# Spreading Vector-engine side work over more weight sub-steps in the second layer: rotary angles, rotation of the shared key part, last merged chunk, output-projection residuals

A Trainium2 kernel in raw Bass, reviewed for correctness before it was run.

## The reference

~~~python
import jax, jax.numpy as jnp
from jax import lax
import numpy as np
D_MODEL = 2048
BATCH = 1
SEQ = 256
DEPTH = 1
CHUNK = 64
D_MIX = D_MODEL
D_LRU = D_MIX // 2
D_POOL = D_MIX - D_LRU
LRU_HEADS = 16
LRU_HEAD_DIM = D_LRU // LRU_HEADS
CONV_WIDTH = 4
LRU_C = 8.0
POOL_WINDOWS = (2, 4, 8, 16)
POOL_GROUPS = len(POOL_WINDOWS)
POOL_GROUP_DIM = D_POOL // POOL_GROUPS
D_FF = ((8 * D_MODEL + 3 * 256 - 1) // (3 * 256)) * 256
N_MOD = 6
EPS = 1e-6
def rmsnorm(x, g):
    xf = x.astype(jnp.float32)
    y = xf * lax.rsqrt(jnp.mean(xf * xf, axis=-1, keepdims=True) + EPS)
    return (y * g.astype(jnp.float32)).astype(x.dtype)
def modulate(h, shift, scale):
    return h * (1 + scale[:, None, :]) + shift[:, None, :]
def causal_dwconv(x, w, b):
    y = lax.conv_general_dilated(
        x, w[:, None, :].astype(x.dtype), window_strides=(1,),
        padding=[(CONV_WIDTH - 1, 0)],
        dimension_numbers=("NWC", "WIO", "NWC"),
        feature_group_count=x.shape[-1])
    return y + b.astype(x.dtype)
def rg_lru(x, w_a, b_a, w_i, b_i, lam):
    bsz, seq, _ = x.shape
    xf = x.astype(jnp.float32)
    xh = xf.reshape(bsz, seq, LRU_HEADS, LRU_HEAD_DIM)
    r = jax.nn.sigmoid(jnp.einsum("bshi,hij->bshj", xh, w_a.astype(jnp.float32)).reshape(bsz, seq, D_LRU)
                       + b_a.astype(jnp.float32))
    i = jax.nn.sigmoid(jnp.einsum("bshi,hij->bshj", xh, w_i.astype(jnp.float32)).reshape(bsz, seq, D_LRU)
                       + b_i.astype(jnp.float32))
    log_a = LRU_C * r * jax.nn.log_sigmoid(lam.astype(jnp.float32))
    a = jnp.exp(log_a)
    mult = jnp.sqrt(-jnp.expm1(2.0 * log_a))
    u = mult * (i * xf)
    def combine(left, right):
        a1, b1 = left
        a2, b2 = right
        return a1 * a2, a2 * b1 + b2
    _, h = lax.associative_scan(combine, (a, u), axis=1)
    return h
def pool_mixer(x, w_pool, ls_pool):
    bsz, seq, _ = x.shape
    xf = x.astype(jnp.float32)
    cs0 = jnp.concatenate([jnp.zeros((bsz, 1, D_POOL), jnp.float32), jnp.cumsum(xf, axis=1)], axis=1)
    pos1 = jnp.arange(1, seq + 1, dtype=jnp.float32)
    outs = []
    for g, w in enumerate(POOL_WINDOWS):
        sl = slice(g * POOL_GROUP_DIM, (g + 1) * POOL_GROUP_DIM)
        c0 = cs0[..., sl]
        upper = c0[:, 1:]
        lower = jnp.concatenate([jnp.zeros((bsz, w - 1, POOL_GROUP_DIM), jnp.float32),
                                 c0[:, :seq - w + 1]], axis=1)
        count = jnp.minimum(pos1, float(w))[None, :, None]
        outs.append((upper - lower) / count - xf[..., sl])
    pooled = jnp.stack(outs, axis=2)
    y = jnp.einsum("bsgc,gcd->bsgd", pooled, w_pool.astype(jnp.float32)) * ls_pool.astype(jnp.float32)
    return y.reshape(bsz, seq, D_POOL)
def first_inputs(seed: int = 0) -> dict:
    key = jax.random.key(seed)
    ks = jax.random.split(key, 24)
    f32 = jnp.float32
    nrm = lambda k, shape, s: jax.random.normal(k, shape, f32) * s
    a0 = jax.random.uniform(ks[12], (DEPTH, D_LRU), f32, 0.9, 0.999)
    s0 = a0 ** (1.0 / LRU_C)
    lam = jnp.log(s0) - jnp.log1p(-s0)
    return {
        "x": nrm(ks[0], (BATCH, SEQ, D_MODEL), 1.0),
        "c": nrm(ks[1], (BATCH, D_MODEL), 1.0),
        "w_ada": nrm(ks[2], (DEPTH, D_MODEL, N_MOD * D_MODEL), 0.5 * D_MODEL ** -0.5),
        "b_ada": nrm(ks[3], (DEPTH, N_MOD * D_MODEL), 0.02),
        "g_norm_mix": 1.0 + nrm(ks[4], (DEPTH, D_MODEL), 0.05),
        "w_in": nrm(ks[5], (DEPTH, D_MODEL, 2 * D_LRU + D_POOL), D_MODEL ** -0.5),
        "w_conv": nrm(ks[6], (DEPTH, CONV_WIDTH, D_LRU), CONV_WIDTH ** -0.5),
        "b_conv": nrm(ks[7], (DEPTH, D_LRU), 0.02),
        "w_rg_a": nrm(ks[8], (DEPTH, LRU_HEADS, LRU_HEAD_DIM, LRU_HEAD_DIM), LRU_HEAD_DIM ** -0.5),
        "b_rg_a": nrm(ks[9], (DEPTH, D_LRU), 0.02),
        "w_rg_i": nrm(ks[10], (DEPTH, LRU_HEADS, LRU_HEAD_DIM, LRU_HEAD_DIM), LRU_HEAD_DIM ** -0.5),
        "b_rg_i": nrm(ks[11], (DEPTH, D_LRU), 0.02),
        "lru_lambda": lam,
        "w_pool": nrm(ks[13], (DEPTH, POOL_GROUPS, POOL_GROUP_DIM, POOL_GROUP_DIM), POOL_GROUP_DIM ** -0.5),
        "ls_pool": 1.0 + nrm(ks[14], (DEPTH, POOL_GROUPS, POOL_GROUP_DIM), 0.1),
        "w_out": nrm(ks[15], (DEPTH, D_MIX, D_MODEL), D_MIX ** -0.5),
        "g_norm_ffn": 1.0 + nrm(ks[16], (DEPTH, D_MODEL), 0.05),
        "w_ffn_gate": nrm(ks[17], (DEPTH, D_MODEL, D_FF), D_MODEL ** -0.5),
        "w_ffn_up": nrm(ks[18], (DEPTH, D_MODEL, D_FF), D_MODEL ** -0.5),
        "w_ffn_down": nrm(ks[19], (DEPTH, D_FF, D_MODEL), D_FF ** -0.5),
        "g_norm_final": 1.0 + nrm(ks[20], (D_MODEL,), 0.05),
    }
def first_block(x, c, w_ada, b_ada, g_norm_mix, w_in, w_conv, b_conv, w_rg_a, b_rg_a,
              w_rg_i, b_rg_i, lru_lambda, w_pool, ls_pool, w_out, g_norm_ffn,
              w_ffn_gate, w_ffn_up, w_ffn_down, g_norm_final):
    dt = x.dtype
    c_act = jax.nn.silu(c)
    for l in range(DEPTH):
        mod = c_act @ w_ada[l] + b_ada[l]
        sh1, sc1, gt1, sh2, sc2, gt2 = jnp.split(mod, N_MOD, axis=-1)
        h = modulate(rmsnorm(x, g_norm_mix[l]), sh1, sc1)
        proj = h @ w_in[l]
        xr = proj[..., :D_LRU]
        gr = proj[..., D_LRU:2 * D_LRU]
        xp = proj[..., 2 * D_LRU:]
        xr = causal_dwconv(xr, w_conv[l], b_conv[l])
        hr = rg_lru(xr, w_rg_a[l], b_rg_a[l], w_rg_i[l], b_rg_i[l], lru_lambda[l])
        y_lru = (hr * jax.nn.gelu(gr.astype(jnp.float32))).astype(dt)
        y_pool = pool_mixer(xp, w_pool[l], ls_pool[l]).astype(dt)
        y = jnp.concatenate([y_lru, y_pool], axis=-1) @ w_out[l]
        x = x + gt1[:, None, :] * y
        h = modulate(rmsnorm(x, g_norm_ffn[l]), sh2, sc2)
        f = (jax.nn.silu(h @ w_ffn_gate[l]) * (h @ w_ffn_up[l])) @ w_ffn_down[l]
        x = x + gt2[:, None, :] * f
    return rmsnorm(x, g_norm_final)
N_HEADS_MLA = 8
Q_LORA_RANK = 512
KV_LORA_RANK = 512
QK_NOPE_DIM = 128
QK_ROPE_DIM = 64
QK_HEAD_DIM = QK_NOPE_DIM + QK_ROPE_DIM
V_HEAD_DIM = 128
MLA_WIDTH = N_HEADS_MLA * V_HEAD_DIM
N_HEADS_SB = 8
SB_HEAD_DIM = 128
SB_WIDTH = N_HEADS_SB * SB_HEAD_DIM
D_FF_2 = -(-8 * D_MODEL // (3 * 256)) * 256
D_IN = Q_LORA_RANK + KV_LORA_RANK + QK_ROPE_DIM + 3 * SB_WIDTH + 2 * D_MODEL
Q_BLOCK = 128
ROPE_THETA = 10000.0
def _rms(x, g):
    xf = x.astype(jnp.float32)
    y = xf * lax.rsqrt(jnp.mean(xf * xf, axis=-1, keepdims=True) + EPS)
    return (y * g.astype(jnp.float32)).astype(x.dtype)
def _rope(x, pos):
    half = x.shape[-1] // 2
    freqs = ROPE_THETA ** (-jnp.arange(half, dtype=jnp.float32) / half)
    ang = pos.astype(jnp.float32)[..., None] * freqs
    cos = jnp.cos(ang)[:, :, None, :]
    sin = jnp.sin(ang)[:, :, None, :]
    xf = x.astype(jnp.float32)
    x1, x2 = xf[..., :half], xf[..., half:]
    return jnp.concatenate([x1 * cos - x2 * sin, x1 * sin + x2 * cos], axis=-1).astype(x.dtype)
def _mla_attention(q, k, v):
    S = q.shape[2]
    scale = QK_HEAD_DIM ** -0.5
    outs = []
    for i in range(S // Q_BLOCK):
        end = (i + 1) * Q_BLOCK
        qb = q[:, :, i * Q_BLOCK:end]
        s = jnp.einsum('bhqd,bhkd->bhqk', qb, k[:, :, :end]).astype(jnp.float32) * scale
        qi = i * Q_BLOCK + jnp.arange(Q_BLOCK)
        ki = jnp.arange(end)
        s = jnp.where(ki[None, :] <= qi[:, None], s, -jnp.inf)
        p = jax.nn.softmax(s, axis=-1).astype(v.dtype)
        outs.append(jnp.einsum('bhqk,bhkd->bhqd', p, v[:, :, :end]))
    return jnp.concatenate(outs, axis=2)
def _stick_breaking(q, k, v):
    S = q.shape[2]
    scale = SB_HEAD_DIM ** -0.5
    outs = []
    for i in range(S // Q_BLOCK):
        end = (i + 1) * Q_BLOCK
        qb = q[:, :, i * Q_BLOCK:end]
        z = jnp.einsum('bhqd,bhkd->bhqk', qb, k[:, :, :end]).astype(jnp.float32) * scale
        qi = i * Q_BLOCK + jnp.arange(Q_BLOCK)
        ki = jnp.arange(end)
        mask = ki[None, :] < qi[:, None]
        log_beta = jax.nn.log_sigmoid(z)
        log_one_minus = jnp.where(mask, jax.nn.log_sigmoid(-z), 0.0)
        tail = lax.cumsum(log_one_minus, axis=3, reverse=True) - log_one_minus
        a = jnp.where(mask, jnp.exp(log_beta + tail), 0.0).astype(v.dtype)
        outs.append(jnp.einsum('bhqk,bhkd->bhqd', a, v[:, :, :end]))
    return jnp.concatenate(outs, axis=2)
def _layer(x, c_act, pos, w_ada, b_ada, g_norm1, g_norm2, w_in, g_q_latent, g_kv_latent,
           w_uq, w_ukv, g_q_head, g_k_head, w_proj_mla, w_proj_sb, w_out, w_ffn_in, w_ffn_out):
    B, S, _ = x.shape
    ada = (c_act @ w_ada + b_ada)[:, None, :]
    sh1, sc1, gt1, sh2, sc2, gt2 = jnp.split(ada, 6, axis=-1)
    h = _rms(x, g_norm1) * (1 + sc1) + sh1
    proj = h @ w_in
    offs = np.cumsum([Q_LORA_RANK, KV_LORA_RANK, QK_ROPE_DIM, SB_WIDTH, SB_WIDTH, SB_WIDTH, D_MODEL])
    c_q, c_kv, k_pe, q_sb, k_sb, v_sb, gl_a, gl_b = jnp.split(proj, [int(o) for o in offs], axis=-1)
    q = (_rms(c_q, g_q_latent) @ w_uq).reshape(B, S, N_HEADS_MLA, QK_HEAD_DIM)
    kv = (_rms(c_kv, g_kv_latent) @ w_ukv).reshape(B, S, N_HEADS_MLA, QK_NOPE_DIM + V_HEAD_DIM)
    k_nope, v = kv[..., :QK_NOPE_DIM], kv[..., QK_NOPE_DIM:]
    k_pe_h = jnp.broadcast_to(k_pe[:, :, None, :], (B, S, N_HEADS_MLA, QK_ROPE_DIM))
    k = jnp.concatenate([k_nope, k_pe_h], axis=-1)
    q = _rms(q, g_q_head)
    k = _rms(k, g_k_head)
    q = jnp.concatenate([q[..., :QK_NOPE_DIM], _rope(q[..., QK_NOPE_DIM:], pos)], axis=-1)
    k = jnp.concatenate([k[..., :QK_NOPE_DIM], _rope(k[..., QK_NOPE_DIM:], pos)], axis=-1)
    y_a = _mla_attention(q.transpose(0, 2, 1, 3), k.transpose(0, 2, 1, 3), v.transpose(0, 2, 1, 3))
    y_a = y_a.transpose(0, 2, 1, 3).reshape(B, S, MLA_WIDTH)
    to_heads = lambda t: t.reshape(B, S, N_HEADS_SB, SB_HEAD_DIM).transpose(0, 2, 1, 3)
    y_b = _stick_breaking(to_heads(q_sb), to_heads(k_sb), to_heads(v_sb))
    y_b = y_b.transpose(0, 2, 1, 3).reshape(B, S, SB_WIDTH)
    merged = jax.nn.sigmoid(gl_a) * (y_a @ w_proj_mla) + jax.nn.sigmoid(gl_b) * (y_b @ w_proj_sb)
    x = x + gt1 * (merged @ w_out)
    h2 = _rms(x, g_norm2) * (1 + sc2) + sh2
    gate, up = jnp.split(h2 @ w_ffn_in, 2, axis=-1)
    x = x + gt2 * ((jax.nn.silu(gate) * up) @ w_ffn_out)
    return x
def second_inputs(seed: int = 0) -> dict:
    key = jax.random.key(seed)
    ks = jax.random.split(key, 24)
    f32 = jnp.float32
    def nrm(k, shape, fan_in):
        return jax.random.normal(k, shape, f32) * (fan_in ** -0.5)
    def gain(k, n):
        return 1.0 + 0.02 * jax.random.normal(k, (DEPTH, n), f32)
    x = jax.random.normal(ks[0], (BATCH, SEQ, D_MODEL), f32)
    c = jax.random.normal(ks[1], (BATCH, D_MODEL), f32)
    offset = jax.random.randint(ks[2], (BATCH, 1), 0, 1024, dtype=jnp.int32)
    positions = offset + jnp.arange(SEQ, dtype=jnp.int32)[None, :]
    return {
        "x": x,
        "c": c,
        "positions": positions,
        "w_ada": nrm(ks[3], (DEPTH, D_MODEL, 6 * D_MODEL), D_MODEL),
        "b_ada": 0.02 * jax.random.normal(ks[4], (DEPTH, 6 * D_MODEL), f32),
        "g_norm1": gain(ks[5], D_MODEL),
        "g_norm2": gain(ks[6], D_MODEL),
        "w_in": nrm(ks[7], (DEPTH, D_MODEL, D_IN), D_MODEL),
        "g_q_latent": gain(ks[8], Q_LORA_RANK),
        "g_kv_latent": gain(ks[9], KV_LORA_RANK),
        "w_uq": nrm(ks[10], (DEPTH, Q_LORA_RANK, N_HEADS_MLA * QK_HEAD_DIM), Q_LORA_RANK),
        "w_ukv": nrm(ks[11], (DEPTH, KV_LORA_RANK, N_HEADS_MLA * (QK_NOPE_DIM + V_HEAD_DIM)), KV_LORA_RANK),
        "g_q_head": gain(ks[12], QK_HEAD_DIM),
        "g_k_head": gain(ks[13], QK_HEAD_DIM),
        "w_proj_mla": nrm(ks[14], (DEPTH, MLA_WIDTH, D_MODEL), MLA_WIDTH),
        "w_proj_sb": nrm(ks[15], (DEPTH, SB_WIDTH, D_MODEL), SB_WIDTH),
        "w_out": nrm(ks[16], (DEPTH, D_MODEL, D_MODEL), D_MODEL),
        "w_ffn_in": nrm(ks[17], (DEPTH, D_MODEL, 2 * D_FF_2), D_MODEL),
        "w_ffn_out": nrm(ks[18], (DEPTH, D_FF_2, D_MODEL), D_FF_2),
    }
def second_block(x, c, positions, w_ada, b_ada, g_norm1, g_norm2, w_in, g_q_latent, g_kv_latent,
              w_uq, w_ukv, g_q_head, g_k_head, w_proj_mla, w_proj_sb, w_out, w_ffn_in, w_ffn_out):
    c_act = jax.nn.silu(c)
    for l in range(DEPTH):
        x = _layer(x, c_act, positions, w_ada[l], b_ada[l], g_norm1[l], g_norm2[l], w_in[l],
                   g_q_latent[l], g_kv_latent[l], w_uq[l], w_ukv[l], g_q_head[l], g_k_head[l],
                   w_proj_mla[l], w_proj_sb[l], w_out[l], w_ffn_in[l], w_ffn_out[l])
    return x
def setup_inputs(seed=0):
    out = dict(first_inputs(seed))
    for name, value in second_inputs(seed + 1).items():
        if name != "x":
            out[name + "_2"] = value
    return out
def reference(
    x, c, w_ada, b_ada, g_norm_mix, w_in, w_conv, b_conv, w_rg_a, b_rg_a, w_rg_i, b_rg_i,
    lru_lambda, w_pool, ls_pool, w_out, g_norm_ffn, w_ffn_gate, w_ffn_up, w_ffn_down,
    g_norm_final, c_2, positions_2, w_ada_2, b_ada_2, g_norm1_2, g_norm2_2, w_in_2,
    g_q_latent_2, g_kv_latent_2, w_uq_2, w_ukv_2, g_q_head_2, g_k_head_2, w_proj_mla_2,
    w_proj_sb_2, w_out_2, w_ffn_in_2, w_ffn_out_2,
):
    x = first_block(
        x, c, w_ada, b_ada, g_norm_mix, w_in, w_conv, b_conv, w_rg_a, b_rg_a, w_rg_i, b_rg_i,
        lru_lambda, w_pool, ls_pool, w_out, g_norm_ffn, w_ffn_gate, w_ffn_up, w_ffn_down,
        g_norm_final,
    )
    return second_block(
        x, c_2, positions_2, w_ada_2, b_ada_2, g_norm1_2, g_norm2_2, w_in_2, g_q_latent_2,
        g_kv_latent_2, w_uq_2, w_ukv_2, g_q_head_2, g_k_head_2, w_proj_mla_2, w_proj_sb_2,
        w_out_2, w_ffn_in_2, w_ffn_out_2,
    )
_drawn_inputs = setup_inputs
def setup_inputs(seed=0):
    import zlib
    import numpy as np
    out = dict(_drawn_inputs(seed))
    spreads = {}
    factors = {'g_norm_mix': 3.612,
     'b_conv': 4.468,
     'b_rg_a': 8.0,
     'b_rg_i': 8.0,
     'ls_pool': 2.705,
     'g_norm_ffn': 3.661,
     'g_norm1_2': 7.178,
     'g_norm2_2': 4.204,
     'g_q_latent_2': 8.0,
     'g_kv_latent_2': 8.0,
     'g_q_head_2': 8.0,
     'g_k_head_2': 8.0}
    for name, (base, spread) in spreads.items():
        noise = np.random.default_rng([zlib.crc32(name.encode()), seed]).standard_normal(out[name].shape)
        drawn = base * np.exp(spread * noise) if base else spread * noise
        out[name] = __import__('jax').numpy.asarray(drawn.astype(out[name].dtype))
    for name, factor in factors.items():
        out[name] = (out[name] * factor).astype(out[name].dtype)
    return out
~~~

## The kernel before

This version passed the check below.

Parts that the change does not touch are left out, as marked.

~~~python
import numpy as np
from contextlib import ExitStack
import concourse.bass as bass
from concourse import mybir
F32 = mybir.dt.float32
F32R = mybir.dt.float32r
I32 = mybir.dt.int32
ALU = mybir.AluOpType
ACT = mybir.ActivationFunctionType
AX_X = mybir.AxisListType.X
T = 256
D = 2048
P = 128
KT = D // P
D_FF = 5632
LRU = 1024
HEADS = 8
EPS = 1e-6
COLS = 512
ADA_COLS = 1024
NF = D_FF // COLS
PARAMS = [("b_ada", 96), ("b_ada_2", 96), ("g_norm_mix", 16), ("g_norm_ffn", 16),
# ... lines 23 to 25 left out
COL = {}
# ... lines 27 to 30 left out
BLOCKS = -(-_at // P)
PERM, TRI, EVEN, ODD, SB_ONE, SB_NEG, MLA_NEG, FREQ, SIGN, N_CONST = 0, 128, 256, 384, 512, 896, 1280, 1664, 1665, 1792
IDENT, ONES, INV, N_BASE = 0, 128, 256, 320
U_WIN1, U_WOUT1, U_FFN1, U_WIN2, U_KPE, U_GATES, U_LAT, U_PROJ, U_WOUT2, U_FFN2 = 0, 24, 40, 172, 204, 205, 237, 244, 260, 276
N_UNITS = 408
ND = NF - 1
A_FFN1, B_FFN1, C_FFN1 = 4 + 2 * ND, 4, 2 + 2 * ND
A_WIN2, B_WIN2 = A_FFN1 + 8, B_FFN1 + 8
LAT = [("A", 8), ("B", 12), ("C", 16), ("A", 0), ("B", 4), ("A", 20), ("B", 24)]
A_LAT, B_LAT, C_LAT = A_WIN2 + 3, B_WIN2 + 3, C_FFN1 + 1 + 1
A_PROJ, B_PROJ, C_PROJ = A_LAT + 2, B_LAT + 2, C_LAT + 4
A_END, C_END = A_PROJ + 2 + 2 * ND, C_PROJ + 2 * ND
MERGED = (2, 3, 0, 1)
Q_WIN1, Q_LAT, Q_PROJ_B, Q_PROJ_A, Q_WOUT2 = 0, 4, 6, 8, 10
NATIVE = ((0, 24), (2 * U_WOUT1, 2 * U_FFN1))
# ... lines 46 to 62 left out
PIECES = [(0, 0), (1, 0), (0, 1), (1, 1), (2, 0), (2, 1), (3, 0), (3, 1)]
H_ORDER = (0, 2, 1, 3, 4, 5, 6, 7)
DOWN_LAST = [(0, 0), (0, 1), (1, 0), (1, 1), (0, 2), (1, 2), (0, 3), (1, 3)]
RING3 = ((2 * U_FFN1, 2 * U_WIN2 + 30), (2 * U_WOUT2 + 8, 2 * U_FFN2 + 64))
NS = 2
SEVEN_FIRST, SEVEN_LAST = 3, NF - 1
N_SEVEN = SEVEN_LAST - SEVEN_FIRST
U_SEVEN = U_FFN2 + 8 + 12 * 2
SUB_SEVEN = 2 * U_SEVEN
PER_SEVEN = 24 + 3 * NS
GATE_END, UP_END = 20, 22
U_AFTER, SUB_AFTER = U_SEVEN + 12 * N_SEVEN, SUB_SEVEN + PER_SEVEN * N_SEVEN
N_SUBS = 2 * N_UNITS + 3 * NS * N_SEVEN
# ... lines 76 to 118 left out
class Count:
    def __init__(self):
        self.at, self.start, self.per, self.turn = 0, 0, 0, None
    def enter(self, turn, per):
        self.start, self.per, self.turn = self.at, per, turn
    def leave(self, turns):
        assert self.at - self.start == self.per, (self.at - self.start, self.per)
        self.at, self.per = self.start + self.per * turns, 0
# ... lines 127 to 132 left out
class Counts:
# ... lines 134 to 141 left out
    def enter(self, turn, **per):
        for name, count in self.all.items():
            count.enter(turn, per.get(name, 0))
    def leave(self, turns):
        for count in self.all.values():
            count.leave(turns)
ADA_AFTER = {n: [first + k * (last - first) // 15 for k in range(KT)] for n, first, last in ((16, 1, 13), (24, 3, 18))}
ADA_REST = [(n, k) for n in range(4, 10) for k in range(KT)]
ADA_BEFORE = 12
ADA_IN_W_IN = {s: 2 if s > 10 else int(s in (7, 10)) for s in range(2, 24)}
ADA_FIRST = ADA_BEFORE + sum(ADA_IN_W_IN.values())
SUM_IN_W_OUT = {9: 6, 17: 7, 26: 8}
ROW_TURN_IN_W_OUT = 6
def build(nc, x, c_rows, positions, rows_src, weights, ada_w, base_const, att_const, rg_a, rg_i, w_pool, out):
    w_in, w_out, w_gate, w_up, w_down, w_in2, w_uq, w_ukv, w_pa, w_pb, w_out2, w_ffin2, w_ffout2 = weights
    with ExitStack() as ctx:
# ... lines 158 to 166 left out
        R = place("R", [P, 88, T])
        end = here[0]
        here[0] = arena
        HID = place("HID", [P, 4, 2 * T], F32R)
        HID_LAST = place("HID_LAST", [P, 4, 2 * T], F32R)
# ... lines 172 to 176 left out
        AHI, ALO = [], []
# ... lines 178 to 182 left out
        X = place("X", [P, 2, D])
        H = place("H", [P, KT, 2 * T], F32R)
        yf_at = here[0]
        here[0] -= 4 * KT * 2 * T
        ADA_H = place("ADA_H", [P, 8, ADA_COLS])
        assert here[0] == yf_at
        HQ = place("HQ", [P, 4, 2 * T], F32R)
        here[0] = yf_at
        YF = place("YF", [P, KT, T])
        RAW = [place(f"RAW{i}", [P, 4, COLS]) for i in range(4)]
        WHI = [place(f"WHI{i}", [P, 2, COLS], F32R) for i in range(2)]
        WLO = [place(f"WLO{i}", [P, 2, COLS], F32R) for i in range(2)]
        WHI += [WHI2, WHI3]
        WLO += [WLO2, WLO3]
        PRM = place("PRM", [P, BLOCKS * P])
        MOD = place("MOD", [P, 192])
        BASE = place("BASE", [P, N_BASE])
        CA = place("CA", [P, 32])
        MC = place("MC", [P, 16])
        SM = place("SM", [P, 64])
        ROW16 = place("ROW16", [KT, P])
        row_dram = nc.dram_tensor("gate_rows", (4, D), F32, kind="Internal").ap()
# ... lines 205 to 209 left out
        ADA = [tiles(64 + 4 * i, 4) for i in range(4)] + [tiles(n, 4) for n in (4, 8, 12, 40)]
        ADA += [ADA_H[:, i, :] for i in range(8)]
        ACC = tiles(80, 4)
        G = tiles(84, 4)
        CRAW = R[0:32, 2, 0:P]
        PRAW = R[:, 0:2, :].rearrange("p a (b c) -> p (a b) c", c=P)
        CON = tiles(64, 7)
        CS = [tiles(71, 1), tiles(72, 1)]
        PS = [ctx.enter_context(nc.psum_tensor(f"PS{i}", [P, 2, 512], F32)) for i in range(4)]
        PAIR = dict(A=PS[0], B=PS[1], C=PS[2], D=PS[3])
        flat = lambda pair: PAIR[pair][:, :, :].rearrange("p a b -> p (a b)")
        four = lambda pair: flat(pair).rearrange("p (a b) -> p a b", a=4)
        SMALL, MISC = PS[3][:, 0, :], PS[3][:, 1, :]
# ... lines 223 to 226 left out
        KPE = tiles(87, 1)
        SC = three(83)
        quad_of = lambda t: tiles(t, 4).rearrange("p (a b) -> p a b", a=4)
        XT = [quad_of(16 + 4 * q) for q in range(4)]
        XP = [tiles(16 + 4 * n, 4).rearrange("p (a b) -> p a b", a=2) for n in range(2)]
        x_hat_of = lambda k: tiles(0, 16).rearrange("p (a b) -> p a b", a=2) if k == 1 else yt
        WIDE = 16 + 144
        BAND = [yf[:, WIDE * n:WIDE * (n + 1)] for n in range(5)]
        LEFT, RIGHT = ([yf[:, 5 * WIDE + 272 * n + at:5 * WIDE + 272 * n + at + w] for n in range(4)]
                       for at, w in ((0, 144), (144, 128)))
        POOLED = [YF[:, 12:16, :], R[:, 16:20, :]]
        FT = [tiles(48 + 2 * n, 2).rearrange("p (a b) -> p a b", a=4) for n in range(4)]
        GT_ROW, GF_ROW = tiles(24, 8), tiles(32, 8)
        TMP = tiles(40, 4).rearrange("p (a b) -> p a b", a=2)
        JUNK = [tiles(44, 2), tiles(46, 2)]
        GAINED = [tiles(56 + 4 * n, 4).rearrange("p (a b) -> p a b", a=2) for n in range(2)]
        SS, RS, MS = SM[:, 32:48], SM[:, 48:52], SM[:, 52:56]
        RS1, TOTAL = SM[:, 48:50], SM[:, 56:58]
        SUM8 = SM[:, 16:24]
        TINY = SM[:, 63:64]
        SUMS = SS.rearrange("p (g t n) -> p g t n", g=2, t=2)
        chunk = lambda t, n: t[:, :, n * 512:(n + 1) * 512]
        USUM = [tiles(n, 4).rearrange("p (a b) -> p a b", a=2) for n in (24, 28, 72, 76, 80)]
        HSUM = tiles(40, 4).rearrange("p (a b) -> p a b", a=4)
        ASUM = [tiles(n, 4).rearrange("p (m a b) -> p m a b", m=4, a=2) for n in (24, 28)]
# ... lines 252 to 254 left out
        KR = lambda hp, a: 28 + 2 * (hp % 2) + a
# ... lines 256 to 258 left out
        sem = lambda n: ctx.enter_context(nc.semaphore(n))
# ... lines 260 to 304 left out
        def _(sp):
# ... lines 306 to 398 left out
            OFF = 2 * 512 + 64
# ... lines 400 to 454 left out
        EXTRA = {U_KPE: 1, **{U_LAT + n: 3 for n in range(7)}}
# ... lines 456 to 467 left out
        def _(pool):
# ... lines 469 to 530 left out
            def operand_low(q):
                pool.wait_ge(a_hi, q + 1)
                pool.tensor_tensor(ALO[q][:, :, :, :], ASUM[q % 2], AHI[q][:, :, :, :].bitcast(F32), ALU.subtract)\
                    .then_inc(a_lo, 1)
            pool.wait_ge(free["B"], B_PROJ + 2)
            for g in (10, 11):
                for k in range(KT):
# ... lines 538 to 549 left out
        def _(act):
# ... lines 551 to 616 left out
            def affine_first(q):
# ... lines 618 to 622 left out
                ins.then_inc(h_hi, 1)
            def affine(k, n, shift, pairs):
                q, tb = PIECES[n]
                act.wait_ge(x_turned, 8 * k - 4 + n + 1)
# ... lines 627 to 634 left out
                ins.then_inc(ft_in, 1)
            def boundary(k, groups, shift, pairs):
                to_ft = lambda n: affine(k, n, shift, pairs)
                if k > 1:
# ... lines 639 to 659 left out
            def gate_row(k):
# ... lines 661 to 663 left out
                nc.scalar.activation(ROW16[:, :], MISC[0:KT, 0:P], ACT.Copy).then_inc(row_ev, 1)
            def win_body(tile, skip=0, before=ACT.Copy, func=ACT.Copy):
                at = lambda n: rf[:, bass.ds((tile + n) * T, 4 * T)]
                for s in range(skip, 16):
# ... lines 668 to 910 left out
            for hp in range(4):
                for s in range(16):
                    hi()
                    if s == 1 and hp == 0:
                        act.wait_ge(pe_sub, c.sub.value(-2))
                        nc.scalar.activation(KPE, PAIR["C"][:, 0, 0:T], ACT.Copy).then_inc(free["C"], 1)
                    if s == 1 and hp:
                        copy_out("B", tiles(8 * hp + 28, 4), ACT.Sigmoid)
# ... lines 919 to 933 left out
                    if s == 13 and hp == 0:
                        act.wait_ge(ang_done, 2)
                        for n in range(2):
                            nc.scalar.activation(CS[n], tiles(74 + n, 1), ACT.Sin).then_inc(trig_done, 1)
                    if s == 15:
                        act.wait_ge(y_mm, hp + 1)
# ... lines 940 to 963 left out
            for n in range(7):
# ... lines 965 to 972 left out
                if n == 3:
                    act.wait_ge(free["A"], A_LAT - 1)
                    act.wait_ge(free["C"], C_LAT)
                    nc.scalar.activation(tiles(77, 1), KPE, ACT.Square).then_inc(hd_sq, 1)
                    head_squares(0)
                if n == 4:
# ... lines 979 to 989 left out
            for hp in range(4):
# ... lines 991 to 1006 left out
                act.wait_ge(pt_mm, hp + 1)
                nc.scalar.activation(SC, PAIR["B"][:, :, 0:384], ACT.Copy).then_inc(pt_ev, 1)
                if hp < 2:
                    head_log(hp + 2)
# ... lines 1011 to 1031 left out
        def _(dve):
            c = Counts()
            def step(ins):
                c.chain.at += 1
                ins.then_inc(dve_chain, 1)
                dve.wait_ge(dve_chain, c.chain.value())
            def lo(n=1):
                for _ in range(n):
                    half, slot = (c.sub.at - (SUB_AFTER if c.sub.at >= SUB_SEVEN else 0)) % 2, c.unit.at % 4
# ... lines 1041 to 1069 left out
            def ada_end():
                dve.wait_ge(ada_red, c.ada_group.value(1))
                if c.ada_group.at < 4:
                    q = c.ada_group.at
                    quad = lambda t: t[:, 0:32].rearrange("p (w n) -> p w n", w=2)[:, :, 4 * q:4 * q + 4]
                    nc.vector.tensor_tensor(quad(MOD), SMALL[:, 0:8].rearrange("p (w n) -> p w n", w=2), quad(PRM), ALU.add)\
                        .then_inc(ada_bias, 1)
                    c.ada_group.at += 1
# ... lines 1078 to 1115 left out
            def split_affine(q):
# ... lines 1117 to 1119 left out
                nc.vector.tensor_tensor(H[:, 4 * q:4 * q + 4, T:2 * T], XT[q],
                                        H[:, 4 * q:4 * q + 4, 0:T].bitcast(F32), ALU.subtract).then_inc(h_quad, 1)
            def gated(src, k, n):
                dve.wait_ge(gt_row, 16 * (k + 1))
                return nc.vector.tensor_tensor(TMP, src, row(GT_ROW, n), ALU.mult)
            def add_gated(k, n):
                nc.vector.tensor_tensor(chunk(X, n), TMP, chunk(X, n), ALU.add).then_inc(x_step, 1)
                dve.wait_ge(x_step, 4 * k + n + 1)
            def last_half(pair, k, tb, freed, end):
# ... lines 1129 to 1131 left out
                else:
                    dve.wait_ge(pe_sub, end)
                ins = nc.vector.tensor_tensor(TMP[:, tb, :], PAIR[pair][:, tb, :], GT_ROW[:, 1536:2048], ALU.mult)
                if tb == 0:
                    step(ins)
# ... lines 1137 to 1180 left out
            def boundary(pair, k, freed, squares):
                end = c.sub.value()
                to_h = lambda n: h_piece(k, n)
                if k == 3:
                    lo()
                if k > 1:
                    last_half(pair, k - 1, 0, freed, end)
                if k == 2:
                    lo()
                stats(k, 0, squares)
                inverse(k, 0)
# ... lines 1192 to 1195 left out
                if k == 1:
                    lo()
                h_piece(k, 0, 2, 4)
                stats(k, 1, squares)
                inverse(k, 1)
                x_hat(k, 2)
                lo()
                x_hat(k, 3)
                h_piece(k, 2, 0, 2)
                h_piece(k, 2, 2, 4)
                to_h(1)
                x_hat(k, 4)
                lo()
                to_h(3)
                x_hat(k, 5)
                lo()
                x_hat(k, 6)
                x_hat(k, 7)
                to_h(4)
                to_h(5)
                lo(2)
                to_h(6)
                to_h(7)
            def residual(pair, k, n, freed):
                dve.wait_ge(pe_sub, c.sub.value(-2))
                gated(PAIR[pair][:, :, :], k, n).then_inc(free[pair], 1)
                dve.wait_ge(free[pair], freed)
                add_gated(k, n)
            def win_body(layer=None, skip=0):
                for s in range(16):
                    if s >= skip:
                        lo()
                    if layer is not None:
                        ada_beside(layer, s, 16)
            def ffn(k, a_free, c_free, skip, layers):
# ... lines 1231 to 1239 left out
                def add_down(n, back=2):
                    dve.wait_ge(pe_sub, c.sub.value(-back))
                    pair = "AC"[n % 2]
                    nc.vector.tensor_tensor(chunk(yt, n), PAIR[pair][:, :, :], chunk(yt, n), ALU.add)\
                        .then_inc(free[pair], 1)
                    return pair
                def fold(n):
                    step(gated(chunk(yt, n), k, n))
                def fold_add(n):
                    step(nc.vector.tensor_tensor(chunk(X, n), TMP, chunk(X, n), ALU.add))
                freed = (a_free - 1, c_free - 1, a_free, c_free)
                def last_gated(n):
                    dve.wait_ge(pe_sub, c.sub.value(-2))
                    pair = "AC"[n % 2]
                    gated(PAIR[pair][:, :, :], k, n).then_inc(free[pair], 1)
                def last_added(n):
                    dve.wait_ge(free["AC"[n % 2]], freed[n])
                    add_gated(k, n)
                def last_gained(n):
                    dve.wait_ge(gf_in, 16)
# ... lines 1260 to 1340 left out
                def body(skip=0, subs=24, up=True, previous=True, layer=None, early=False):
                    for s in range(subs):
                        if s >= skip:
                            lo()
                        if s == 18 and early:
                            product(3)
# ... lines 1347 to 1371 left out
                for s in range(16):
                    lo()
                    if s == 1 and k != 3:
                        product(10)
# ... lines 1376 to 1386 left out
                for s in range(16):
                    lo()
                    if s == 1:
                        product()
# ... lines 1391 to 1461 left out
            for _ in range(ADA_BEFORE - 4):
                ada_rest()
            lo(2)
            for _ in range(4):
                ada_rest()
            for s in range(2, 24):
                lo()
                if s < 10:
                    convolution(s - 2)
# ... lines 1471 to 1493 left out
            def residual_of(n, last, freed):
                dve.wait_ge(pe_sub, 2 * U_WOUT1 + last + 1)
                pair = W_OUT1_PAIR[n]
                gated(PAIR[pair][:, :, :], 0, n).then_inc(free[pair], 1)
                dve.wait_ge(free[pair], freed)
                add_gated(0, n)
            for _ in range(24):
                ada_rest()
# ... lines 1502 to 1518 left out
            for s in range(6, 16):
                lo()
                if 7 <= s < 15:
                    tb, q = divmod(s - 7, 4)
# ... lines 1523 to 1527 left out
            for s in range(16):
                lo()
                ada_beside(1, s, 16)
                if s == 6:
                    dve.wait_ge(lat_sq, 2)
                    half = YF[:, 0:8, :].rearrange("p (n h t) c -> p n h (t c)", n=2, h=2)
                    step(nc.vector.tensor_tensor(half[:, :, 0, :], half[:, :, 0, :], half[:, :, 1, :], ALU.add))
                    nc.vector.tensor_tensor(YF[:, 0:5:4, :], YF[:, 0:5:4, :], YF[:, 1:6:4, :], ALU.add)\
                        .then_inc(lat_folded, 1)
                if s == 14:
                    dve.wait_ge(lat_rt, 1)
                if s in (14, 15):
                    n = s - 14
                    name = ("g_q_latent_2", "g_kv_latent_2")[n]
                    for t in range(4):
                        ins = nc.vector.scalar_tensor_tensor(R[:, 4 * n + t, :], R[:, 4 * n + t, :],
                                                             PRM[:, COL[name] + t:COL[name] + t + 1], YF[:, 8 + n, :],
                                                             ALU.mult, ALU.mult)
            ins.then_inc(lat_ev, 1)
            lo(2)
            whole, turns, ang = tiles(73, 1).bitcast(I32), tiles(76, 1), tiles(77, 1)
            c1 = 6.28125
            c2 = float(np.round((2 * np.pi - c1) * 2 ** 20) / 2 ** 20)
            c3 = float(2 * np.pi - c1 - c2)
            def angle(n):
                if n == 0:
                    dve.wait_ge(con_in, 16)
                    dve.wait_ge(pos_in, 16)
                    step(nc.vector.tensor_copy(turns, whole))
                    step(nc.vector.tensor_scalar(ang, turns, CON[:, FREQ:FREQ + 1], None, ALU.mult))
                quarter, shift = ((0.25, float(np.pi / 2)), (0.0, 0.0))[n]
                r = tiles(74 + n, 1)
                step(nc.vector.tensor_scalar(turns, ang, float(1 / (2 * np.pi)), quarter, ALU.mult, ALU.add))
                step(nc.vector.tensor_copy(whole, turns))
                step(nc.vector.tensor_copy(turns, whole))
                step(nc.vector.scalar_tensor_tensor(r, turns, -c1, ang, ALU.mult, ALU.add))
                step(nc.vector.scalar_tensor_tensor(r, turns, -c2, r, ALU.mult, ALU.add))
                step(nc.vector.scalar_tensor_tensor(r, turns, -c3, r, ALU.mult, ALU.add))
                step(nc.vector.tensor_scalar(r, r, shift, 3.1415925, ALU.add, ALU.min))
                nc.vector.tensor_scalar(r, r, -3.1415925, None, ALU.max).then_inc(ang_done, 1)
            both = lambda at: CON[:, at:at + 384].rearrange("p (a b) -> p a b", a=1).to_broadcast([P, 2, 384])
            for hp in range(4):
                for s in range(16):
                    lo()
                    if s == 2:
                        dve.wait_ge(z_mm, hp + 1)
                        step(nc.vector.scalar_tensor_tensor(three(78), PAIR["C"][:, :, 0:384], 128 ** -0.5,
                                                            both(SB_ONE), ALU.mult, ALU.mult))
                        nc.vector.tensor_tensor(three(78), three(78), both(SB_NEG), ALU.add).then_inc(z_dve, 1)
                    if s == 6:
                        dve.wait_ge(z_act, hp + 1)
                        if hp:
                            dve.wait_ge(a_act, hp)
                        nc.vector.scalar_tensor_tensor(tiles(84, 3), tiles(78, 3), 0.0, tiles(81, 3), ALU.max, ALU.add)\
                            .then_inc(sp_done, 1)
                    if s == 9:
                        dve.wait_ge(u_mm, hp + 1)
                        nc.vector.tensor_tensor(three(84), three(78), PS[3][:, :, 0:384], ALU.subtract)\
                            .then_inc(w_dve, 1)
                    if s == 8 and hp == 1:
                        c.quad.at += 1
                        dve.wait_ge(h_hi, c.quad.value())
                        nc.vector.tensor_tensor(HQ[:, :, T:2 * T], R[:, 0:4, :], HQ[:, :, 0:T].bitcast(F32),
                                                ALU.subtract).then_inc(h_quad, 1)
                    if s in (7, 11) and hp == 0:
                        angle((s - 7) // 4)
                    if s == 15 and hp == 0:
                        dve.wait_ge(trig_done, 2)
                        step(nc.vector.tensor_scalar(CS[1], CS[1], CON[:, SIGN:SIGN + 1], None, ALU.mult))
            lo(2)
            def merge_b(g):
                dve.wait_ge(pe_sub, c.sub.value())
                nc.vector.tensor_tensor(tiles(48 + 4 * g, 4), flat("C"), tiles(48 + 4 * g, 4), ALU.mult)\
                    .then_inc(free["C"], 1)
            col = lambda name: PRM[:, COL[name]:COL[name] + 1]
            def rope_gains(hp):
                dve.wait_ge(hd_sq, 1 + 3 * (hp + 1))
                if hp == 0:
                    nc.vector.tensor_scalar(KPE, KPE, col("k_rope"), None, ALU.mult).then_inc(rope_in, 1)
                nc.vector.tensor_scalar(R[:, 16 + hp, :], R[:, 16 + hp, :], col("q_rope"), None, ALU.mult)\
                    .then_inc(rope_in, 1)
            def fold_squares(hp):
                dve.wait_ge(hd_sq, 1 + 3 * (hp + 1))
                for nope, rope, rows in ((78, 80, slice(0, 64)), (79, 80, slice(64, P)), (81, 77, slice(0, 64)),
                                         (82, 77, slice(64, P))):
                    ins = nc.vector.tensor_tensor(R[rows, nope, :], R[rows, rope, :], R[rows, nope, :], ALU.add)
                ins.then_inc(hd_folded, 1)
            def nope_scaled(hp):
                dve.wait_ge(hd_rt, hp + 1)
                for a in range(2):
                    nc.vector.scalar_tensor_tensor(R[:, 8 + 2 * hp + a, :], R[:, 8 + 2 * hp + a, :], col("g_q_head_2"),
                                                   R[:, 73 + a, :], ALU.mult, ALU.mult)
                    nc.vector.scalar_tensor_tensor(R[:, 2 * hp + a, :], R[:, 2 * hp + a, :], col("g_k_head_2"),
                                                   R[:, 75 + a, :], ALU.mult, ALU.mult)
            def rope_scaled(hp):
                dve.wait_ge(rope_swap, hp + 2)
                for n, tile in ((0, KPE), (1, R[:, 16 + hp, :])):
                    if n == 0 and hp:
                        continue
                    step(nc.vector.tensor_tensor(R[:, 86, :], SMALL[:, n * T:(n + 1) * T], CS[1], ALU.mult))
                    step(nc.vector.tensor_tensor(tile, tile, CS[0], ALU.mult))
                    step(nc.vector.tensor_tensor(tile, tile, R[:, 86, :], ALU.add))
                for a in range(2):
                    h = slice(64 * a, 64 * a + 64)
                    nc.vector.tensor_tensor(R[h, 16 + hp, :], R[h, 16 + hp, :], R[h, 73 + a, :], ALU.mult)
                    ins = nc.vector.tensor_tensor(R[h, KR(hp, a), :], R[h, 87, :], R[h, 75 + a, :], ALU.mult)
                ins.then_inc(hd_scaled, 1)
            split(1, src=R, first=1)
            for n in range(7):
                if n == 4:
                    rope_gains(0)
                    fold_squares(0)
                if n == 5:
                    fold_squares(1)
                lo()
                if n == 5:
                    nope_scaled(0)
                lo()
                if n in (1, 2):
                    split(1, first=n + 1)
                if n == 3:
                    step(nc.vector.memset(tiles(28, 4), 0.0))
                if n == 5:
                    rope_scaled(0)
                    rope_gains(1)
            for hp in range(4):
                dve.wait_ge(s_mm, hp + 1)
                step(nc.vector.scalar_tensor_tensor(SC, PAIR["A"][:, :, 0:384], 192 ** -0.5, both(MLA_NEG), ALU.mult,
                                                    ALU.add))
                for a in range(2):
                    for qb, (k0, k1) in enumerate(((0, 128), (128, 384))):
                        n = 2 * a + qb
                        ins = nc.vector.tensor_reduce(SM[:, n:n + 1], SC[:, a, k0:k1], AX_X, ALU.max)
                step(ins)
                nc.vector.tensor_scalar(SM[:, 0:4], SM[:, 0:4], -1.0, None, ALU.mult).then_inc(s_dve, 1)
                if hp == 1:
                    rope_gains(3)
                if hp < 3:
                    nope_scaled(hp + 1)
                lo(2)
                dve.wait_ge(p_act, hp + 1)
                step(nc.vector.reciprocal(SM[:, 8:12], SM[:, 4:8]))
# ... lines 1670 to 1680 left out
                merge_b(hp)
                lo(2)
                if hp == 2:
                    split(1, first=0)
# ... lines 1685 to 1687 left out
                dve.wait_ge(pe_sub, 2 * U_PROJ + 16 + 4 * (n + 1))
                c.chain.at += 1
                nc.vector.tensor_tensor(ga(MERGED[n]), flat("AB"[n % 2]), ga(MERGED[n]), ALU.mult).then_inc(dve_chain, 1)
            def merge_a_added(n):
                pair, g = "AB"[n % 2], MERGED[n]
                dve.wait_ge(dve_chain, c.chain.value())
                dve.wait_ge(free["C"], C_PROJ)
                nc.vector.tensor_tensor(chunk(yt, g), ga(g).rearrange("p (a b) -> p a b", a=2),
                                        tiles(48 + 4 * g, 4).rearrange("p (a b) -> p a b", a=2), ALU.add)\
                    .then_inc(free[pair], 1)
            for n in range(4):
                for t in range(4):
                    if n or t >= 2:
                        lo()
                    if t == 0 and n >= 2:
                        split_merged(n - 2)
                    if n and t == 1:
                        merge_a_gated(n - 1)
                    if n and t == 2:
                        merge_a_added(n - 1)
            lo()
            split_merged(2)
            lo()
            merge_a_gated(3)
            merge_a_added(3)
            lo(2)
            for g in range(4):
                for s in range(8):
                    if g or s >= 4:
                        lo()
                    if g == 0 and s == 4:
                        split_merged(3)
                    if g and s == 1:
                        residual("BA"[g % 2], 2, g - 1, (A_PROJ if g % 2 else B_PROJ) + 1 + g // 3)
            modulation(COL["g_norm2_2"], mod_at(1, 4), 22)
            boundary("B", 3, B_PROJ + 2, 21)
            ffn(3, A_END, C_END, 6, (1, None))
            end = c.sub.value()
            for tb in range(2):
                last_half("C", 3, tb, C_END, end)
            assert c.unit.at == N_UNITS
        @block.tensor
        def _(pe):
            c = Counts()
            def mm(o, a, b, start, stop=False):
                return nc.tensor.matmul(o, a, b, start=start, stop=stop, skip_group_check=True)
            def low_ready(more=0):
                at = c.sub.at + more
                pe.wait_ge(lo_done, c.sub.value(more + 1) - native_before(at))
            def sub(pair, src, k0, first, last, kind="W", counted=True, middle=lambda: None):
                (j, _), used, o = ring(c.sub.at), c.all[pair], PAIR[pair]
                low_ready()
                if first and used.at:
                    pe.wait_ge(free[pair], used.value())
                for k in range(8 if kind == "K" else 0):
                    kk, n = k0 + k, slice(k % 4 * P, (k % 4 + 1) * P)
                    mm(o[:, 0, 0:T], WHI[j][:, k // 4, n], src[:, kk, 0:T], first and k == 0)
                    mm(o[:, 0, 0:T], WHI[j][:, k // 4, n], src[:, kk, T:2 * T], False)
# ... lines 1746 to 1766 left out
            def by_tokens(pair, src, k0, first, before=lambda tb: None, middle=lambda: None,
                          counted=True, second=lambda tb: None):
                used, o, js = c.all[pair], PAIR[pair], [ring(c.sub.at + i)[0] for i in range(2)]
                if first and used.at:
                    pe.wait_ge(free[pair], used.value())
# ... lines 1772 to 1834 left out
            def ada_sum(acc=ACC):
# ... lines 1836 to 1838 left out
                for j in range(8):
                    ins = mm(SMALL[:, j:j + 1], acc[:, j * P:(j + 1) * P], ones[:, 0:1], True, True)
                ins.then_inc(ada_red, 1)
                c.ada_group.at += 1
# ... lines 1843 to 1861 left out
            def stay_warm(pair, n):
                for _ in range(n):
                    nc.tensor.transpose(PAIR[pair][:, 1, 0:P], ident, ident)
            def turn(k, n, pairs):
                q, tb = PIECES[n]
# ... lines 1867 to 1869 left out
                for t in range(4):
                    at = (4 * q + t) * P
                    ins = nc.tensor.transpose(PAIR[pairs[q % 2]][:, tb, t * P:(t + 1) * P], x_hat_of(k)[:, tb, at:at + P],
                                              ident)
                ins.then_inc(x_turned, 1)
# ... lines 1875 to 1891 left out
            def native(pair, src, quad, first, last, kind, then={}):
                used, o = c.all[pair], PAIR[pair]
                for s in range(2):
                    w = raw_of(c.sub.at)
# ... lines 1896 to 1912 left out
            def native_by_tokens(pair, src, middle):
                w = [raw_of(c.sub.at + s) for s in range(2)]
                for tb in range(2):
                    for t0 in range(4):
                        ins = mm(PAIR[pair][:, tb, :], src[:, t0, tb * P:(tb + 1) * P], w[t0 // 2][:, t0 % 2, :], False,
                                 t0 == 3)
                        if tb and t0 % 2:
# ... lines 1920 to 2155 left out
            heads_of = lambda hp: ((0, 2 * hp), (1, 2 * hp + 1))
            value = lambda tile, h, tb: rf[:, (tile + 4 * (h // 4)) * T + tb * 512 + h % 4 * P:][:, 0:P]
            def logits(hp):
                if hp == 0:
# ... lines 2160 to 2163 left out
                for a, h in heads_of(hp):
                    q, k = R[:, 8 + h, :], R[:, 16 + h, :]
                    mm(PAIR["C"][:, a, 0:256], k[:, 0:P], q, True, True)
                    ins = mm(PAIR["C"][:, a, 256:384], k[:, P:T], q[:, P:T], True, True)
                ins.then_inc(z_mm, 1)
            def tails(hp):
# ... lines 2170 to 2179 left out
            def weighted(hp):
                pe.wait_ge(a_act, hp + 1)
                for a, h in heads_of(hp):
                    w, o = three(81)[:, a, :], PAIR["C"][:, 0, a * T:(a + 1) * T]
                    mm(o, value(24, h, 0), w[:, 0:256], True)
                    ins = mm(o[:, 128:256], value(24, h, 1), w[:, 256:384], False, True)
# ... lines 2186 to 2200 left out
            def swaps(hp):
                if hp == 0:
                    pe.wait_ge(rope_in, 1)
                    mm(SMALL[:, 0:T], CON[:, PERM:PERM + P], KPE, True, True).then_inc(rope_swap, 1)
                pe.wait_ge(rope_in, hp + 2)
                mm(SMALL[:, T:2 * T], CON[:, PERM:PERM + P], R[:, 16 + hp, :], True, True).then_inc(rope_swap, 1)
            for n, (pair, tile) in enumerate(LAT):
                pe.wait_ge(h_quad, Q_LAT + (1 if n < 3 else 2))
                src, k0 = (HQ, 0) if n < 3 else (H, 4)
# ... lines 2210 to 2217 left out
            for hp in range(4):
# ... lines 2219 to 2221 left out
                for a, h in heads_of(hp):
                    q, qr, k, kr = R[:, 8 + h, :], R[:, 16 + hp, :], R[:, h, :], R[:, KR(hp, a), :]
                    for qs, ks, at in ((slice(0, P), slice(0, P), slice(0, 128)),
                                       (slice(P, T), slice(0, T), slice(128, 384))):
                        mm(PAIR["A"][:, a, at], q[:, qs], k[:, ks], True)
                        ins = mm(PAIR["A"][:, a, at], qr[:, qs], kr[:, ks], False, True)
                ins.then_inc(s_mm, 1)
                if hp < 3:
# ... lines 2230 to 2233 left out
                def probabilities_turn():
# ... lines 2235 to 2237 left out
                    for a in range(2):
                        for b in range(3):
                            n = slice(b * P, (b + 1) * P)
                            ins = nc.tensor.transpose(PAIR["B"][:, a, n], SC[:, a, n], ident)
                    ins.then_inc(pt_mm, 1)
                for s in range(4):
# ... lines 2244 to 2271 left out
def kernel(**inputs):
# ... lines 2273 to 2276 left out
    def dram(name, a):
        a = np.ascontiguousarray(a)
        arrays[f"in_{name}"] = a
        return nc.dram_tensor(f"in_{name}", a.shape, mybir.dt.from_np(a.dtype), kind="ExternalInput").ap()
    ktiles = lambda name: dram(name, np.asarray(inputs[name]).reshape(np.shape(inputs[name])[-2:]))\
        .rearrange("(k p) n -> p k n", p=P)
    weights = [ktiles(n) for n in ("w_in", "w_out", "w_ffn_gate", "w_ffn_up", "w_ffn_down", "w_in_2", "w_uq_2",
# ... lines 2284 to 2287 left out
    for name, n in PARAMS:
        source = {"q_rope": "g_q_head_2", "k_rope": "g_k_head_2"}.get(name, name)
        a = dram(f"row_{name}", np.asarray(inputs[source]).reshape(1, -1))
        width = a.shape[1] // n
        if width == P:
# ... lines 2293 to 2299 left out
        else:
            at, parts = COL[name], ((0, 64), (64, 128)) if "rope" in name else ((0, 128),)
            for c0, c1 in parts:
                first = 128 if "rope" in name else 0
                rows_src.append((at // P, at % P, 1, c0, c1, a[:, first:first + c1 - c0]))
    gates = [dram(n, np.asarray(inputs[n])[0]).rearrange("(t e) i j -> e i t j", e=2) for n in ("w_rg_a", "w_rg_i")]
    w_pool = dram("w_pool", np.asarray(inputs["w_pool"])[0]).rearrange("g (k p) n -> p (g k) n", p=P)
    base = np.zeros((P, N_BASE), np.float32)
    base[:, IDENT:IDENT + P] = np.eye(P)
    base[:, ONES:ONES + P] = 1.0
    for g in range(4):
        for t in range(16):
            base[:, INV + 16 * g + t] = np.float32(1.0) / np.float32(min(t + 1, 2 << g))
    i = np.arange(P)
    row, col = i[:, None], i[None, :]
    con = np.zeros((P, N_CONST), np.float32)
    con[:, PERM:PERM + P] = (row // 32 ^ 1 == col // 32) & (row % 32 == col % 32)
    con[:, TRI:TRI + P] = row >= col
# ... lines 2318 to 2327 left out
    out = nc.dram_tensor("out_0", (T, D), F32, kind="ExternalOutput").ap()
# ... lines 2329 to 2334 left out
~~~

## The change

The change breaks up bursts of Vector work that sit between the low-part weight conversions (`lo()`), so that TensorE waits less for the next sub-step. The angle reduction becomes `angle_turns` and `angle`, one sub-step apart, and the rotation of the shared key part `KPE` moves out of `rope_scaled(0)` to one conversion earlier. A conversion now sits between `merge_a_gated(3)` and `merge_a_added(3)`. Each second-layer output-projection residual for chunks 0 to 2 is split into a gating step at `s == 1` and an add at `s == 2`.

~~~diff
--- before.py
+++ after.py
@@ -1548,19 +1548,19 @@
             whole, turns, ang = tiles(73, 1).bitcast(I32), tiles(76, 1), tiles(77, 1)
             c1 = 6.28125
             c2 = float(np.round((2 * np.pi - c1) * 2 ** 20) / 2 ** 20)
             c3 = float(2 * np.pi - c1 - c2)
-            def angle(n):
+            def angle_turns(n):
                 if n == 0:
                     dve.wait_ge(con_in, 16)
                     dve.wait_ge(pos_in, 16)
                     step(nc.vector.tensor_copy(turns, whole))
                     step(nc.vector.tensor_scalar(ang, turns, CON[:, FREQ:FREQ + 1], None, ALU.mult))
-                quarter, shift = ((0.25, float(np.pi / 2)), (0.0, 0.0))[n]
-                r = tiles(74 + n, 1)
-                step(nc.vector.tensor_scalar(turns, ang, float(1 / (2 * np.pi)), quarter, ALU.mult, ALU.add))
+                step(nc.vector.tensor_scalar(turns, ang, float(1 / (2 * np.pi)), (0.25, 0.0)[n], ALU.mult, ALU.add))
                 step(nc.vector.tensor_copy(whole, turns))
                 step(nc.vector.tensor_copy(turns, whole))
+            def angle(n):
+                r, shift = tiles(74 + n, 1), (float(np.pi / 2), 0.0)[n]
                 step(nc.vector.scalar_tensor_tensor(r, turns, -c1, ang, ALU.mult, ALU.add))
                 step(nc.vector.scalar_tensor_tensor(r, turns, -c2, r, ALU.mult, ALU.add))
                 step(nc.vector.scalar_tensor_tensor(r, turns, -c3, r, ALU.mult, ALU.add))
                 step(nc.vector.tensor_scalar(r, r, shift, 3.1415925, ALU.add, ALU.min))
@@ -1588,10 +1588,12 @@
                         c.quad.at += 1
                         dve.wait_ge(h_hi, c.quad.value())
                         nc.vector.tensor_tensor(HQ[:, :, T:2 * T], R[:, 0:4, :], HQ[:, :, 0:T].bitcast(F32),
                                                 ALU.subtract).then_inc(h_quad, 1)
-                    if s in (7, 11) and hp == 0:
-                        angle((s - 7) // 4)
+                    if hp == 0 and s in (7, 11):
+                        angle_turns((s - 7) // 4)
+                    if hp == 0 and s in (8, 12):
+                        angle((s - 8) // 4)
                     if s == 15 and hp == 0:
                         dve.wait_ge(trig_done, 2)
                         step(nc.vector.tensor_scalar(CS[1], CS[1], CON[:, SIGN:SIGN + 1], None, ALU.mult))
             lo(2)
@@ -1618,16 +1620,15 @@
                     nc.vector.scalar_tensor_tensor(R[:, 8 + 2 * hp + a, :], R[:, 8 + 2 * hp + a, :], col("g_q_head_2"),
                                                    R[:, 73 + a, :], ALU.mult, ALU.mult)
                     nc.vector.scalar_tensor_tensor(R[:, 2 * hp + a, :], R[:, 2 * hp + a, :], col("g_k_head_2"),
                                                    R[:, 75 + a, :], ALU.mult, ALU.mult)
+            def rotated(n, tile, swapped):
+                dve.wait_ge(rope_swap, swapped)
+                step(nc.vector.tensor_tensor(R[:, 86, :], SMALL[:, n * T:(n + 1) * T], CS[1], ALU.mult))
+                step(nc.vector.tensor_tensor(tile, tile, CS[0], ALU.mult))
+                step(nc.vector.tensor_tensor(tile, tile, R[:, 86, :], ALU.add))
             def rope_scaled(hp):
-                dve.wait_ge(rope_swap, hp + 2)
-                for n, tile in ((0, KPE), (1, R[:, 16 + hp, :])):
-                    if n == 0 and hp:
-                        continue
-                    step(nc.vector.tensor_tensor(R[:, 86, :], SMALL[:, n * T:(n + 1) * T], CS[1], ALU.mult))
-                    step(nc.vector.tensor_tensor(tile, tile, CS[0], ALU.mult))
-                    step(nc.vector.tensor_tensor(tile, tile, R[:, 86, :], ALU.add))
+                rotated(1, R[:, 16 + hp, :], hp + 2)
                 for a in range(2):
                     h = slice(64 * a, 64 * a + 64)
                     nc.vector.tensor_tensor(R[h, 16 + hp, :], R[h, 16 + hp, :], R[h, 73 + a, :], ALU.mult)
                     ins = nc.vector.tensor_tensor(R[h, KR(hp, a), :], R[h, 87, :], R[h, 75 + a, :], ALU.mult)
@@ -1640,8 +1641,9 @@
                 if n == 5:
                     fold_squares(1)
                 lo()
                 if n == 5:
+                    rotated(0, KPE, 2)
                     nope_scaled(0)
                 lo()
                 if n in (1, 2):
                     split(1, first=n + 1)
@@ -1708,18 +1710,24 @@
             lo()
             split_merged(2)
             lo()
             merge_a_gated(3)
+            lo()
             merge_a_added(3)
-            lo(2)
+            lo()
             for g in range(4):
                 for s in range(8):
                     if g or s >= 4:
                         lo()
                     if g == 0 and s == 4:
                         split_merged(3)
                     if g and s == 1:
-                        residual("BA"[g % 2], 2, g - 1, (A_PROJ if g % 2 else B_PROJ) + 1 + g // 3)
+                        pair = "BA"[g % 2]
+                        dve.wait_ge(pe_sub, c.sub.value(-2))
+                        gated(PAIR[pair][:, :, :], 2, g - 1).then_inc(free[pair], 1)
+                    if g and s == 2:
+                        dve.wait_ge(free[pair], (A_PROJ if g % 2 else B_PROJ) + 1 + g // 3)
+                        add_gated(2, g - 1)
             modulation(COL["g_norm2_2"], mod_at(1, 4), 22)
             boundary("B", 3, B_PROJ + 2, 21)
             ffn(3, A_END, C_END, 6, (1, None))
             end = c.sub.value()
~~~

## The check

The check is the build for the chip, then a run in the instruction-level simulator with its race detector on. The run must end, and the outputs must be finite and agree with the reference within bounds. The ways it can end:

A. it passes
B. a data race: two accesses to the same memory (SBUF, PSUM or DRAM) that nothing orders, a PSUM bank conflict among them
C. a semaphore race: a wait that different increments can meet, or an increment or clear that is not ordered with a wait and can change what the wait sees
D. deadlock or hang: instructions wait on each other for ever, whether the build finds the cycle, the simulator stops, or the run times out
E. NaN or inf turns up in an output or on the way
F. wrong values: finite, but they differ from the reference by more than the check allows
G. a read of memory that was never written or still holds another tile's data, or an access out of bounds
H. the build refuses the kernel: no space, an operand or instruction that the hardware rules do not allow, or a check of the builder such as low-precision accumulation
I. the chip stops the program with an error

## The review, before the run

The arithmetic is unchanged. The risk lies in ordering: an operation moved across a `lo()` can close a wait cycle or outrun a buffer's owner.

**Angles.**
- `turns`, `whole`, `ang` and `r` are tiles 76, 73, 77 and 74/75. Work between the halves touches WLO or tiles 78 to 86, so `turns` survives from s=7 to 8 and from s=11 to 12.
- `angle_turns(1)` overwrites `turns` at s=11, after `angle(0)` at s=8.
- The quarter and shift constants match the old table.
- ACT waits `ang_done` 2 at s=13, after its own `hi()`. Both engines enter this loop at sub 410: ACT's s=1 wait, `c.sub.value(-2)`, means 410, the end of the KPE unit. DVE's s=12 therefore needs only hi(12), and no cycle forms.

**KPE rotation.**
- `swaps(0)` increments `rope_swap` to 1 for KPE and 2 for tile 16. Both matmuls write the SMALL bank. Waiting for 2 keeps the DVE read of `SMALL[:, 0:T]` clear of the second PE write; waiting for 1 would collide.
- PE's read of KPE is complete by then. ACT's Square of KPE is covered by `hd_sq` ≥ 4 in `rope_gains(0)`.
- Scratch tile 86 was last part of `tiles(84, 3)` in stick-breaking. ACT's squares follow that work, and DVE has waited for them.
- `rope_scaled(0)` reuses tile 86 only after stepped instructions. `R[h, 87, :]` is read after the rotation's last `step`.
- For hp > 0 the wait is still hp + 2. `rope_gains(1)`, which allows the next swap, still follows `rope_scaled(0)`.
- Cycle check: DVE enters the LAT loop two subs ahead. After the first `lo()` of n=5 it has converted 13 of 14 LAT subs, so PE can finish units 0 to 5 and half of unit 6. The new wait is safe if `swaps(0)` comes before the last LAT sub. Its inputs `rope_in` 1 and 2 are given at n=4. `nope_scaled(0)` already waited at this point for `hd_rt`, another PE-dependent result. The call site is not shown.

**Last merged chunk.**
- `merge_a_added(n)` ran after sub offset 22, 26 and 30 of U_PROJ for n = 0 to 2. For n=3 it moves from 33 to 34, the regular spacing.
- `split_merged` follows at 24, 28, 32 and 36, so the gap of two subs now holds for every n.
- The inserted `lo()` is W_OUT2 sub +2. With a ring of two it needs sub +0 consumed: `merge_a_gated(3)` already waited for all of PROJ, and sub +0 needs nothing from `merge_a_added(3)`. The ring of three starts only at +8.
- `free["B"]` is still raised after the PSUM read, and `dve_chain` still orders the gated product before the add.

**Residuals.**
- At g=1, s=1 `c.sub` is W_OUT2 + 10, so `value(-2)` is 8, exactly group 0.
- The `free` thresholds are unchanged: A+1, B+1, A+2. The wait before `add_gated` proves that TMP is written.
- `lo()` does not touch TMP (tiles 40 to 43) or X. PE may reuse the pair at once, since the only PSUM read is done.
- `x_step` now arrives after sub +10 instead of +9. ACT would deadlock only if it waited for that chunk between hi(+9) and hi(+10). That code is hidden, and an ACT wait so tight would already have stalled it.

**Counts, bounds and numerics.** There are still 28 + 2 + 2 conversions around W_OUT2, and the chain count is the same. No tile, shape or dtype is new. The local `pair` shadows nothing visible, since the helpers that use a pair name take or set their own.

The place of least trust is `rotated(0, KPE, 2)` ahead of the last LAT `lo()`. Next comes the later `x_step`. Either could only fail as a hang.

A 0.75, B 0.05, C 0.02, D 0.14, E 0.005, F 0.015, G 0.01, H 0.005, I 0.005

Forecast: A

## The result

The version passed the check. It also gave the right result on a Trainium2 chip.

## An earlier try

An earlier version of this change failed with a data race:

~~~text
PsumBankConflict: PSUM bank conflict (core 0): DVE READ(PS3) and the earlier PE WRITE(PS3) both use PSUM bank 6, partitions 0-31, and nothing orders them: the earlier instruction is PE instruction #6890 and engine DVE is only synchronized with PE instructions through #6889. Two engines may not access one 2048-byte PSUM bank within the same 32-partition quadrant at the same time, reads included and whether or not their bytes overlap (here partitions 0-127 on PE and 0-127 on DVE): the bank is one single-ported RAM per partition and the hardware does not arbitrate. On trn2 the NEFF runs to completion and NRT reports TRAINIUM_NC_ERROR_TYPE_PSUM_COLLISION (NRT_EXEC_COMPLETED_WITH_ERR, code 1004), a colliding read can return corrupted data and a colliding Activation or DVE write is mostly dropped; measured for every pairing of a PE write, an Activation read or write and a DVE read or write in one block, clean across quadrants and across banks. Order the two with a semaphore wait, or put them on different banks. (neuron-cc's scheduler fences such pairs, in a pass concourse does not run; Tile serializes the accesses to each PSUM bank.)
[cut]
~~~

From that version to this one:

~~~diff
--- before.py
+++ after.py
@@ -1636,19 +1636,19 @@
             split(1, src=R, first=1)
             for n in range(7):
                 if n == 4:
                     rope_gains(0)
                     fold_squares(0)
                 if n == 5:
                     fold_squares(1)
                 lo()
                 if n == 5:
-                    rotated(0, KPE, 1)
+                    rotated(0, KPE, 2)
                     nope_scaled(0)
                 lo()
                 if n in (1, 2):
                     split(1, first=n + 1)
                 if n == 3:
                     step(nc.vector.memset(tiles(28, 4), 0.0))
                 if n == 5:
                     rope_scaled(0)
                     rope_gains(1)
~~~

## Which parts matter

Each of these was run through the same check:

- the change without its part at lines 1712 to 1721 (from `merge_a_added(3)`) of the kernel before: passed the check

## Why

The riskiest place was the early rotation of `KPE`, `rotated(0, KPE, 2)`, and the earlier try decides what holds it up. `SMALL` is `PS[3][:, 0, :]`, one PSUM bank. `swaps(0)` writes it twice: `SMALL[:, 0:T]` from `KPE`, then `SMALL[:, T:2 * T]` from `R[:, 16 + hp, :]`. Each matmul carries `.then_inc(rope_swap, 1)`, so the count reads 1 after the first and 2 after the second.

The rotation reads only `SMALL[:, 0:T]`. By data dependence a wait for 1 would do: the swapped columns are complete and PE has finished reading `KPE`. The earlier try used that wait and failed. The tool reported a DVE read and a PE write of PS3, both on PSUM bank 6, with DVE synchronized only through the PE instruction before the write. That fits the second matmul, which writes other columns of the same bank. The Trainium skill's PSUM page says that engines collide by bank and 32-partition quadrant, disjoint columns included.

Waiting for 2 puts the DVE read after both writes. The old code had this cover without a comment: `rope_scaled(0)` began with `dve.wait_ge(rope_swap, hp + 2)`, which is 2, and only then read either half. The one-number change from 1 to 2 is the whole difference between the failing and the passing version.

On the other side of the read, `swaps(1)` waits for `rope_in` 3. That count comes from `rope_gains(1)`, which still follows `rope_scaled(0)` in DVE order. So the next swap's write of the bank cannot overtake the rotation.

A wait moved earlier can also close a cycle. After the first `lo()` of n = 5, DVE has made 2 + 10 + 1 = 13 of the 14 LAT conversions. DVE then waits for `rope_swap` 2, and the remaining conversion comes after that wait in its order. If PE needed that conversion before its second swap, both would stop. The call of `swaps(0)` is not printed; the passing run shows that PE reaches it in time.

The angle split holds because no printed line writes `turns` (tile 76) from s = 7 to 8 or from 11 to 12 outside the two helpers, or `ang` (tile 77) from s = 7 to 12 after `angle_turns(0)`; the passing run speaks for the lines left out. `angle_turns(1)` overwrites `turns` only at s = 11, after `angle(0)` at s = 8. Calling `angle_turns(1)` before `angle(0)` had used `turns` would have given wrong angles (not run).

In the last part, `merge_a_added(3)` still waits on `dve_chain` for the gated product, one conversion later. The residual still waits for `pe_sub`: at g = 1, s = 1 the count is ten subs into W_OUT2, so `c.sub.value(-2)` is eight, exactly group 0. `dve.wait_ge(free[pair], ...)` still stands between the write of `TMP` and its use in `add_gated`.

The run with lines 1712 to 1721 in their old form also passed. The angle split and the `KPE` move therefore do not depend on that part. Whether any part makes the kernel faster is not shown.

## On a chip

Here the chip run is in hand: this version gave the right result on a Trainium2 chip, which shows its values right in that run. For the rejected wait for 1, for which no chip run is shown, the PSUM page of the Trainium skill says that a colliding read mostly returns wrong data, near the edge of the overlap even without an error. A right value on one chip run would therefore not have shown that wait to be sound.

## The review in hindsight

The forecast was right, and the step that decided it is this: "Waiting for 2 keeps the DVE read of `SMALL[:, 0:T]` clear of the second PE write; waiting for 1 would collide." The earlier try failed in just that way, so the review had both the count and the reason. Reading `swaps` to its second matmul, rather than stopping at the one that feeds `KPE`, made the difference.

These sub counts were also sound. The 13 of 14 LAT conversions, the regular spacing of `merge_a_added`, and eight finished subs at g = 1, s = 1 all agree with the printed loops.

One sentence went further than the printed code: "Either could only fail as a hang." For the early rotation that also needs no other PE or ACT use of the same bank in the new window. The review did not say so; the passing run with the race detector closes the point. The cycle through `swaps(0)` was kept as a condition, with the note that the call site is not shown, which is where it belonged.

## What to carry to other kernels

When a PSUM read moves earlier, find every matmul that writes the same bank, and every access of another engine to it, not only the matmul that makes the columns being read. Check that something orders each of them before the read or after it, because a wait that satisfies the data dependence can still leave a bank conflict, as the earlier try shows. When a combined step is split, carry over what its one wait was covering. Then check that the engine raising the awaited count does not need work that the waiter does only afterwards.
